# A change to a kernel

A Trainium2 kernel in raw Bass. Each change is traced through the code before it is run; then its result is given, and at the end why.

## The inputs

From the reference program:

~~~python
D_MODEL = 1024
BATCH = 1
SEQ = 256
DEPTH = 1
DEC_BATCH = 1
DEC_SEQ = 64
PAST_LEN = 256
CHUNK = 64
EPS = 1e-6
MLSTM_HEADS = 4
MLSTM_HEAD_DIM = D_MODEL // MLSTM_HEADS
MLSTM_WIDTH = MLSTM_HEADS * MLSTM_HEAD_DIM
CONV_W = 4
GMLP_GROUPS = 4
GMLP_WIDTH = D_MODEL
GMLP_GROUP_DIM = GMLP_WIDTH // GMLP_GROUPS
GMLP_CHUNK = 128
N_MEM = 256
MEM_HEADS = 4
MEM_HEAD_DIM = D_MODEL // MEM_HEADS
MEM_WIDTH = MEM_HEADS * MEM_HEAD_DIM
N_BRANCH = 3
N_GROUPS = 4
EXPERTS_PER_GROUP = 8
N_EXPERTS = N_GROUPS * EXPERTS_PER_GROUP
TOP_K = 2
D_EXPERT = 256
IN_COLS = 4 * MLSTM_WIDTH + 2 * MLSTM_HEADS + 2 * GMLP_WIDTH + MEM_WIDTH + N_BRANCH * D_MODEL
kernel_name = "hybrid_mlstm_gmlp_memattn_hmoe_step"
~~~

The reference program's inputs, by name, type and shape:

~~~text
x_prompt: float32 [1, 256, 1024]
x_sample: float32 [1, 64, 1024]
mem_prompt: float32 [1, 256, 1024]
cache_mem_k: float32 [1, 1, 256, 4, 256]
cache_mem_v: float32 [1, 1, 256, 4, 256]
state_mlstm_C: float32 [1, 1, 4, 256, 256]
state_mlstm_n: float32 [1, 1, 4, 256]
state_mlstm_m: float32 [1, 1, 4]
state_mlstm_conv: float32 [1, 1, 3, 2048]
norm_mix_g: float32 [1, 1024]
w_in: float32 [1, 1024, 10248]
mlstm_i_b: float32 [1, 4]
mlstm_f_b: float32 [1, 4]
mlstm_conv_w: float32 [1, 4, 2048]
mlstm_conv_b: float32 [1, 2048]
mlstm_norm_g: float32 [1, 1024]
gmlp_norm_g: float32 [1, 1024]
gmlp_norm_b: float32 [1, 1024]
gmlp_w_s: float32 [1, 4, 128, 128]
gmlp_b_s: float32 [1, 4, 128]
mem_norm_g: float32 [1, 1024]
w_mem_k: float32 [1, 1024, 1024]
w_mem_v: float32 [1, 1024, 1024]
w_br_mlstm: float32 [1, 1024, 1024]
w_br_gmlp: float32 [1, 1024, 1024]
w_br_mem: float32 [1, 1024, 1024]
w_out: float32 [1, 1024, 1024]
norm_moe_g: float32 [1, 1024]
w_router_group: float32 [1, 1024, 4]
b_router_group: float32 [1, 4]
w_router_expert: float32 [1, 1024, 32]
b_router_expert: float32 [1, 32]
w_exp_gate: float32 [1, 32, 1024, 256]
w_exp_up: float32 [1, 32, 1024, 256]
w_exp_down: float32 [1, 32, 256, 1024]
norm_final_g: float32 [1024]
~~~

## The kernel

This version passes the check below. Parts that the changes do not touch are left out, as marked.

~~~python
import numpy as np
from contextlib import ExitStack
import concourse.bass as bass
from concourse import mybir
FP32 = mybir.dt.float32
FP32R = mybir.dt.float32r
I32 = mybir.dt.int32
U32 = mybir.dt.uint32
ALU = mybir.AluOpType
ACT = mybir.ActivationFunctionType
AX = mybir.AxisListType
D = 1024
KC = D // 128
TP, TS = 256, 64
T = TP + TS
TILES = [(0, 128), (128, 128), (256, 64)]
H, HD = 4, 256
CW = 4
NMEM = 256
G, EPG, DE = 4, 8, 256
E = G * EPG
# ... lines 22 to 24 left out
RING = 2
UW = 2048
# ... lines 27 to 30 left out
SLOTS = 128
LEVELS = -(-T // SLOTS)
NS = 6
STREAM = []
for _x in range(E):
    STREAM += [(_x, "A"), (_x, "B")]
    if _x:
        STREAM += [(_x - 1, "D")]
# ... lines 39 to 45 stand in the diff
P_MIX, P_MEM, P_MOE, P_HN, P_CW, P_CB, P_ALL = 0, 8, 16, 24, 32, 96, 112
def make_steps():
    units, steps = [], []
    def step(kind, *args, ring="ms", eng="D", **kw):
        steps.append(dict(kind=kind, args=args, ring=ring, eng=eng, **kw))
# ... lines 51 to 55 left out
        for half in range(2):
# ... lines 57 to 159 left out
STEPS, UNITS = make_steps()
# ... lines 161 to 163 left out
_by_name = {}
# ... lines 165 to 172 left out
def build_kernel(nc, ins, outs):
    I, O = ins, outs
    ctx = ExitStack()
    with ctx:
        def sb(name, shape, dt=FP32):
            return ctx.enter_context(nc.sbuf_tensor(name, shape, dt))
        def sem(name):
            return ctx.enter_context(nc.semaphore(name))
        place = [0]
# ... lines 182 to 184 left out
        def rounded(name, off, *dims):
            return nc.alloc_sbuf_tensor_at(name, [128, *dims], FP32R, offset=ARENA_AT + 4 * off, align_bytes=32)
        def at(off, *dims):
            n = int(np.prod(dims))
            assert off + n <= ARENA, (off, n)
            v = arena[:, off:off + n]
            if len(dims) == 2:
                v = v.rearrange("p (a b) -> p a b", b=dims[1])
            elif len(dims) == 3:
                v = v.rearrange("p (a b c) -> p a b c", b=dims[1], c=dims[2])
            elif len(dims) == 4:
                v = v.rearrange("p (a b c d) -> p a b c d", b=dims[1], c=dims[2], d=dims[3])
            return v
# ... lines 198 to 203 left out
        XS = region(3 * D)
        xs_tm = at(XS, 3, D)
# ... lines 206 to 212 left out
        RING0 = region(RING * UW)
        ringw = at(RING0, RING, UW)
        SP0 = region(2 * 2 * UW)
# ... lines 216 to 236 left out
        B0 = place[0]
# ... lines 238 to 261 left out
        assert off[0] <= ARENA and off[0] - B0 >= 0, off[0]
        MIX0 = B0 + 3 * H * (HD + 2) + KC * T + 3 * HD + 2 * 2 * TS + 2 * 2 * (HD + 2)
        pair_v = rounded("pair_v", MIX0, KC, 2, TS)
        pair_gv = rounded("pair_gv", Q0 + 3 * D, KC, 2, TS)
        pair_mix = rounded("pair_mix", MIX0, KC, 2, TS)
        gm_g = at(BR0 + 2 * UW, D)
        y_tm = at(B0, 3, D)
        hnT = at(B0 + 2 * KC * T, KC, T)
# ... lines 270 to 278 stand in the diff
        lgT = at(SP0 + 3 * D, T)
# ... lines 280 to 286 stand in the diff
        pone_r = rounded("pone_r", off[0], 2, 3, G * GW)
        take(2, 3, G * GW)
# ... lines 289 to 291 left out
        key = take(3, G)
# ... lines 293 to 304 left out
        ident = sb("ident", [128, 128])
        iota = sb("iota", [128, E])
        slotno = sb("slotno", [128, SLOTS])
        iog = sb("iog", [128, 3, G])
        before = sb("before", [128, 128])
# ... lines 310 to 334 left out
        junk = sb("junk", [128, HD])
        nmx = sb("nmx", [128, H, 3])
        sume = sb("sume", [128, H, 3])
        rse = sb("rse", [128, H, 3])
        den = sb("den", [128, 2])
        bst = sb("bst", [128, 3, 12])
        bag = sb("bag", [128, 3, 2])
        gidx = sb("gidx", [128, 3, 8], U32)
        eidx = sb("eidx", [128, 3, 8], U32)
# ... lines 344 to 349 stand in the diff
        s_x, s_mem, s_par, s_par2, s_par3, s_ws = sem("x_loaded"), [sem("mem_loaded0"), sem("mem_loaded1")], sem("gate_params_loaded"), sem("rows_loaded"), sem("late_params_loaded"), sem("ws_loaded")
        s_const = sem("constants")
# ... lines 352 to 357 left out
        s_xs = sem("x_scaled")
        ready = {"pj": sem("pj_ready"), "ms": sem("ms_ready"), "hx": sem("hx_ready")}
        freed = {(r, e): sem(f"{r}_evacuated_{e}") for r in ("pj", "ms", "hx") for e in "AD"}
# ... lines 361 to 377 left out
        s_bs, s_spm = sem("spatial_bias_loaded"), sem("u_gated")
        s_gelu, s_pair, s_top = sem("gv_sample_gelu"), sem("sample_parts_paired"), sem("sample_high_copied")
# ... lines 380 to 386 stand in the diff
        s_xnh, s_xnl, s_mnh, s_mnl = sem("xn_high"), sem("xn_rest"), sem("mn_high"), sem("mn_rest")
        s_avh, s_hTh, s_hTl = sem("attention_high"), sem("heads_high"), sem("heads_rest")
# ... lines 389 to 395 stand in the diff
        m_ht, m_hth, m_htl = sem("moe_hT"), sem("moe_hT_high"), sem("moe_hT_rest")
        m_yh, m_yl = sem("moe_y_high"), sem("moe_y_rest")
        m_scatter, m_add = sem("scattered"), sem("residual_added")
        t_key = sem("level_keys")
        s_frs, s_fin, s_yout = sem("final_scale"), sem("y_final"), sem("y_out")
        block = ctx.enter_context(nc.Block())
        NPJ, NMS = len(_ring_steps["pj"]), len(_ring_steps["ms"])
        def done(*name):
            s = _by_name[name]
            return freed[s["ring"], s["eng"]], s["evacuated"]
        def until(engine, semaphore, value):
            if not isinstance(value, int) or value > 0:
                engine.wait_ge(semaphore, value)
# ... lines 409 to 413 left out
        def _(sp):
            for r0, name in ((P_MIX, "norm_mix_g"), (P_MEM, "mem_norm_g")):
                sp.dma_start(prows[r0:r0 + 8, :], I[name][0, :].rearrange("(c p) -> c p", p=128)).then_inc(s_gains, 16)
            for i in range(2):
                sp.dma_start(mem_tm[:, i, :], I["mem_prompt"][0, i * 128:(i + 1) * 128, :]).then_inc(s_mem[i], 16)
            def load_unit(lv, u):
                x, part = STREAM[u]
                if isinstance(lv, int) and u < NS:
                    if u == 0:
                        sp.wait_ge(*done("br", 0, 7))
                    elif u == 1:
                        sp.wait_ge(*done("gate", 1, 7))
                    elif u == 2:
# ... lines 427 to 437 stand in the diff
                        sp.dma_start(dst[:, k * D:(k + 1) * D], I["w_exp_down"][0, x, k * 128:(k + 1) * 128, :]).then_inc(m_full[u % NS], 16)
                else:
                    k0 = 0 if part == "A" else 4
                    for j, name in enumerate(("w_exp_gate", "w_exp_up")):
                        src = I[name][0, x].rearrange("(p k) n -> p k n", k=KC)[:, k0:k0 + 4, :]
                        sp.dma_start(dst[:, j * D:(j + 1) * D].rearrange("p (k n) -> p k n", n=DE), src).then_inc(m_full[u % NS], 16)
            for n, (name, col) in enumerate(UNITS):
                if n == RING:
                    for i, (t0, rows_) in enumerate(TILES):
                        src = I["x_prompt"][0, t0:t0 + rows_, :] if i < 2 else I["x_sample"][0, :, :]
                        sp.dma_start(x_tm[0:rows_, i, :], src).then_inc(s_x, 16)
                if n >= RING:
                    sp.wait_ge(u_lo, n - RING + 1)
                src = I[name][0, :, col:col + 256].rearrange("(k p) n -> p k n", p=128)
                sp.dma_start(ringw[:, n % RING, :].rearrange("p (k n) -> p k n", n=256), src).then_inc(unit_full[n % RING], 16)
# ... lines 453 to 458 left out
            sp.wait_ge(s_more, 1)
            need = sp.value_load(more[0:1, 0:1], min_val=0, max_val=LEVELS - 1)
# ... lines 461 to 465 left out
            for i, (t0, n) in enumerate(TILES):
                sp.wait_ge(s_fin, need * 3 + (i + 1))
                dst = O["y_prompt"][0, t0:t0 + n, :] if i < 2 else O["y_sample"][0]
                sp.dma_start(dst, y_tm[0:n, i, :]).then_inc(s_yout, 16)
            sp.wait_ge(s_yout, 48)
        @block.tensor
        def _(pe):
            mm, tr = nc.tensor.matmul, nc.tensor.transpose
# ... lines 474 to 485 left out
            for s in STEPS:
# ... lines 487 to 501 left out
                elif s["ring"] == "hx":
                    for e in "AD":
                        pe.wait_ge(freed["ms", e], _seen["ms", e])
                b = bank_of(s)
                if s["ring"] == "pj":
                    n = s["unit"]
                    if n:
                        pe.wait_ge(u_lo, n + 1)
# ... lines 510 to 524 left out
                elif kind in ("memk", "memv"):
# ... lines 526 to 528 left out
                    for k in range(KC):
                        if n == 0 and k == KC // 2:
                            pe.wait_ge(u_lo, 1)
# ... lines 532 to 551 left out
                elif kind == "xT":
                    i, half = a
                    n = TILES[i][1]
                    pe.wait_ge(s_xs, i + 1)
                    for j in range(4):
                        last = tr(b[:, j * 128:j * 128 + n], xs_tm[0:n, i, (4 * half + j) * 128:(4 * half + j + 1) * 128], ident[0:n, 0:n])
                elif kind == "memT":
                    i, half = a
# ... lines 560 to 562 left out
                elif kind == "gains":
                    pe.wait_ge(s_const, 1)
# ... lines 565 to 667 left out
                elif kind == "hT":
                    i, half = a
# ... lines 670 to 680 left out
                elif kind == "hnT":
                    c, = a
                    for j, i in enumerate(RES_ORDER[c // 2]):
                        t0, n = TILES[i]
                        pe.wait_ge(s_xs, 3 + 3 * (c // 2) + j + 1)
                        last = tr(b[:, t0:t0 + n], xs_tm[0:n, i, c * 128:(c + 1) * 128], ident[0:n, 0:n])
                elif kind == "lgt":
                    pe.wait_ge(s_lgT, 1)
                    for i, (t0, n) in enumerate(TILES):
                        last = tr(b[0:n, i * 128:i * 128 + 128], lgT[:, t0:t0 + n], ident[:, :])
                elif kind == "ranks":
                    pe.wait_ge(s_route, 1)
                    ohc = ohg.rearrange("p i g -> p (i g)")
                    mm(b[:, 0:3 * G], before[:, :], ohc, start=True, stop=False)
                    mm(b[:, G:3 * G], ones128[:, :], ohc[:, 0:2 * G], start=False, stop=False)
                    last = mm(b[:, 2 * G:3 * G], ones128[:, :], ohc[:, 0:G], start=False, stop=True)
                elif kind == "totals":
# ... lines 698 to 721 stand in the diff
                for g in range(G):
                    for part in range(2):
                        for i in range(3):
                            cs = slice(g * GW, (g + 1) * GW)
                            last = mm(ms[:, 0, cs], og[:, i, g, :], pone_r[:, part, i, cs],
                                      start=g + part + i == 0, stop=part + i == 3, skip_group_check=True)
                last.then_inc(m_comb, 1)
            def onehots_T(lv, g):
                if g >= 2:
                    pe.wait_ge(m_ohT, G * lv + g - 1)
                for i in range(3):
                    last = tr(ms[:, 2 + g % 2, i * 128:(i + 1) * 128], og_f[:, i, g, :], ident[:, :])
                last.then_inc(m_tr, 1)
            def gate_up(lv, x, part):
                u, g = AT[x, part], x // EPG
                k0 = 0
                if part == "A":
# ... lines 739 to 751 stand in the diff
                pe.wait_ge(m_hid, E * lv + x + 1)
                until(pe, m_htl, E * lv + x - 1)
                if x < 2:
                    pe.wait_ge(m_combined, lv + 1)
                for c in range(2):
                    last = tr(ms[:, x % 2, c * 128:c * 128 + 128], hid[:, x % 2, c * 128:c * 128 + 128], ident[:, :])
                last.then_inc(m_ht, 1)
            def down(lv, x):
                u, e = AT[x, "D"], x % EPG
                pe.wait_ge(m_lo, NU * lv + u + 1)
# ... lines 762 to 764 left out
                for half in range(2):
                    for c in range(2):
                        for m, (xp, wp) in enumerate(PARTS):
                            last = mm(pj[:, 2 + half, :], hidT[:, x % 2, xp, c, :], w_r[u % NS][:, wp, c * D + half * 512:c * D + half * 512 + 512],
                                      start=e == 0 and c + m == 0, stop=e == EPG - 1 and c == 1 and m == 2)
                last.then_inc(m_used, 1)
            def scatter(lv, g, k):
                o = OUTS_OF[g][k]
                i, half = o // 2, o % 2
                gg = G * lv + g
# ... lines 775 to 780 stand in the diff
                    pe.wait_ge(m_yl, 2 * gg + half + 1)
                for part in range(2):
# ... lines 783 to 793 stand in the diff
                    if x:
# ... lines 795 to 800 stand in the diff
                down(lv, E - 1)
                for o in range(6):
                    scatter(lv, G - 1, o)
            pe.wait_ge(*done("res", 3, 2))
# ... lines 805 to 807 left out
            need = pe.value_load(more[0:1, 0:1], min_val=0, max_val=LEVELS - 1)
            with pe.If(need >= 1):
# ... lines 810 to 813 left out
        def _(act):
# ... lines 815 to 828 left out
            def unit_first_part(n):
                act.wait_ge(unit_full[n % RING], 16 * (n // RING + 1))
                if n >= RING:
                    act.wait_ge(ready["pj"], _last_use[n - RING] + 1)
                af(unit_r[n % RING][:, 0, :], ringw[:, n % RING, :], ACT.Copy).then_inc(u_hi, 1)
            def first_unit_high(half, signal):
                cs = slice(half * (UW // 2), half * (UW // 2) + UW // 2)
                af(unit_r[0][:, 0, cs], ringw[:, 0, cs], ACT.Copy).then_inc(signal, 1)
            def memory_squares(i):
                af(xs_tm[:, i, :], mem_tm[:, i, :], ACT.Square, accum_out=ssx[:, 3 + i:4 + i]).then_inc(s_ss, 1)
# ... lines 839 to 847 stand in the diff
                af(g_, g_, ACT.Gelu_apprx_tanh).then_inc(s_gelu, 1)
            def silu(c):
# ... lines 850 to 852 left out
            for s in STEPS:
                kind, a = s["kind"], s["args"]
                mine = s["ring"] and s["eng"] == "A"
                if mine:
                    b, free = bank_of(s), freed[s["ring"], "A"]
                    act.wait_ge(ready[s["ring"]], s["at"] + 1)
# ... lines 859 to 864 left out
                elif kind == "xnorm":
                    act.wait_ge(s_x, 48)
                    for i, (t0, n) in enumerate(TILES):
                        af(xs_tm[0:n, i, :], x_tm[0:n, i, :], ACT.Square, accum_out=ssx[0:n, i:i + 1]).then_inc(s_ss, 1)
                    act.wait_ge(s_var, 2)
                    af(sd[:, 0:3], var[:, 0:3], ACT.Sqrt).then_inc(s_sd, 1)
                elif kind == "xT" and a[1] == 1:
# ... lines 872 to 874 left out
                    af(xn_r[:, 0, :, t0:t0 + n], xnT[:, :, t0:t0 + n], ACT.Copy).then_inc(s_xnh, 1)
                elif kind == "memT" and a[1] == 1:
# ... lines 877 to 881 left out
                    af(mn_r[:, 0, :, i * 128:i * 128 + 128], mnT[:, :, i * 128:i * 128 + 128], ACT.Copy).then_inc(s_mnh, 1)
# ... lines 883 to 902 left out
                elif kind in ("memk", "memv"):
# ... lines 904 to 906 left out
                    af(dst[:, a[1], a[0] * 256:a[0] * 256 + 256], b[:, 0:256], ACT.Copy, scale=rs[:, 3 + a[1]:4 + a[1]]).then_inc(free, 1)
                elif kind == "mq":
                    af(mqT[:, a[0], :], b[:, 0:T], ACT.Copy, scale=QSCALE).then_inc(free, 1)
# ... lines 910 to 918 left out
                elif kind == "av":
                    h, which = a
                    t0, n = (0, TP) if which == 0 else (TP, TS)
                    act.wait_ge(ready["ms"], s["at"] + 1)
                    af(br_r[:, 0, 2 * h:2 * h + 2, t0:t0 + n], bank_of(s)[:, 0:2 * n].rearrange("p (a t) -> p a t", t=n), ACT.Copy).then_inc(s_avh, 1)
# ... lines 924 to 944 left out
                elif kind == "v":
                    u, i = a
                    n = TILES[i][1]
                    if i == 2:
                        act.wait_ge(ready["pj"], s["at"] + 1)
                    af(v_tm[0:n, i, u, 0:HD], bank_of(s)[0:n, 0:HD], ACT.Copy).then_inc(s_top if i == 2 else free, 1)
                elif kind == "cvT":
                    af(cvs[:, a[0], :], b[0:48, 0:128], ACT.Copy).then_inc(free, 1)
# ... lines 953 to 961 left out
                elif kind == "c1" and a[1] == 0:
# ... lines 963 to 965 left out
                    af(c1p[:, dk, 0:HD + 1], b[:, 0:HD + 1], ACT.Copy).then_inc(free, 1)
# ... lines 967 to 979 left out
                elif kind == "gv":
                    u, i = a
                    n = TILES[i][1]
                    if i == 2:
                        act.wait_ge(ready["pj"], s["at"] + 1)
                        af(gv_tm[0:n, i, u * 256:u * 256 + 256], bank_of(s)[0:n, 0:256], ACT.Copy).then_inc(s_top, 1)
# ... lines 986 to 991 left out
                elif kind == "hT" and a[1] == 1:
# ... lines 993 to 997 left out
                    af(br_r[:, 0, :, t0:t0 + n], oT[:, :, t0:t0 + n], ACT.Copy).then_inc(s_hTh, 1)
                elif kind == "sp":
# ... lines 1000 to 1004 left out
                    af(u_r[:, 0, c, :], uT[:, c, :], ACT.Copy).then_inc(s_uh, 1)
                elif kind == "br" and a[0] == 1:
                    c = a[1]
                    if c == 0:
                        act.wait_ge(*done("br", 0, 7))
                        act.wait_ge(*done("sp", 7))
# ... lines 1011 to 1013 left out
                    af(mix_r[:, 0, c, :], mixT[:, c, :], ACT.Copy).then_inc(s_mixh, 1)
# ... lines 1015 to 1021 left out
                elif kind == "res":
                    u, i = a
                    n = TILES[i][1]
                    k = 3 * u + s["place"]
                    if k in (1, 4):
                        unit_high(0, k // 4)
                    if k == 0:
                        act.wait_ge(s_gvout, 16)
# ... lines 1030 to 1040 stand in the diff
                elif kind == "hnT" and a[0] % 2 == 0:
                    c, = a
                    af(hnT[:, c, :], b[:, 0:T], ACT.Copy).then_inc(free, 1)
                elif kind == "moe_norm":
                    act.wait_ge(s_var, 5)
# ... lines 1046 to 1054 stand in the diff
                    act.wait_ge(s_lgx, 1)
# ... lines 1056 to 1065 stand in the diff
                if x == 0:
                    act.wait_ge(m_combined, lv + 1)
                af(sgh[:, x % 2, :], pj[:, x % 2, 0:DE], ACT.Silu, scale=comb[:, x // EPG, EPG:EPG + 1]).then_inc(m_silu, 1)
            def hidden_high(lv, x):
                act.wait_ge(m_ht, E * lv + x + 1)
                if x >= 2:
                    act.wait_ge(m_used, NU * lv + AT[x - 2, "D"] + 1)
                af(hidT[:, x % 2, 0, :, :].rearrange("p a b -> p (a b)"), ms[:, x % 2, 0:DE], ACT.Copy).then_inc(m_hth, 1)
            def onehots_T(lv, g):
                act.wait_ge(m_tr, G * lv + g + 1)
                af(ohT[:, g, :], ms[:, 2 + g % 2, 0:384], ACT.Copy).then_inc(m_ohT, 1)
            def y_high(lv, g):
                act.wait_ge(m_used, NU * lv + AT[EPG * g + EPG - 1, "D"] + 1)
                until(act, m_scatter, 6 * (G * lv + g))
# ... lines 1080 to 1089 stand in the diff
                    if g and e == 1:
                        y_high(lv, g - 1)
                    if x + 1 < E:
# ... lines 1093 to 1098 stand in the diff
                    if x < E:
                        unit_high(lv, AT[x, "D"])
                y_high(lv, G - 1)
# ... lines 1102 to 1104 left out
                for k, o in enumerate(OUTS_OF[G - 1]):
                    i, half = o // 2, o % 2
                    n, cs = TILES[i][1], slice(half * 512, half * 512 + 512)
                    act.wait_ge(m_add, 6 * G * lv + (6 * (G - 1) + k + 1))
                    af(y_tm[0:n, i, cs], x_tm[0:n, i, cs], ACT.Square, scale=D ** -0.5, accum_out=ssx[0:n, 2 * i + half:2 * i + half + 1]).then_inc(s_ss, 1)
# ... lines 1110 to 1112 left out
            need = act.value_load(more[0:1, 0:1], min_val=0, max_val=LEVELS - 1)
            with act.If(need >= 1):
                with act.Fori(1, LEVELS) as lv:
# ... lines 1116 to 1123 stand in the diff
        @block.vector
        def _(dve):
            v = nc.vector
# ... lines 1127 to 1155 left out
            v.memset(var[:, :], 1.0)
            v.memset(sq[:, :, :], 1.0)
            v.memset(ssx[:, :], 1.0).then_inc(s_init, 1)
# ... lines 1159 to 1172 stand in the diff
            def rest(dst, x, high, count, value, signal):
                dve.wait_ge(count, value)
                v.tensor_tensor(dst, x, high, ALU.subtract).then_inc(signal, 1)
            def unit_rest(lv, u):
                dve.wait_ge(m_hi, NU * lv + u + 1)
                v.tensor_tensor(w_r[u % NS][:, 1, :], raw_w[u % NS], w_r[u % NS][:, 0, :], ALU.subtract).then_inc(m_lo, 1)
# ... lines 1179 to 1190 left out
            for s in STEPS:
                kind, a = s["kind"], s["args"]
                mine = s["ring"] and s["eng"] == "D"
                if (mine and kind != "router") or kind == "sc":
                    b, free = bank_of(s), freed[s["ring"], "D"]
                    dve.wait_ge(ready[s["ring"]], s["at"] + 1)
# ... lines 1197 to 1202 left out
                elif kind == "xnorm":
# ... lines 1204 to 1207 left out
                    for i, (t0, n) in enumerate(TILES):
                        v.tensor_scalar(xs_tm[0:n, i, :], x_tm[0:n, i, :], rs[0:n, i:i + 1], None, ALU.mult).then_inc(s_xs, 1)
                elif kind in ("xT", "memT"):
                    i, half = a
                    n = TILES[i][1]
                    dst, t0, p0 = {"xT": (xnT, TILES[i][0], P_MIX), "memT": (mnT, i * 128, P_MEM)}[kind]
                    gain = prT[:, p0 + 4 * half:p0 + 4 * half + 4].unsqueeze(2).to_broadcast([128, 4, n])
                    v.tensor_tensor(dst[:, 4 * half:4 * half + 4, t0:t0 + n], b.rearrange("p (a t) -> p a t", t=128)[:, :, 0:n], gain, ALU.mult).then_inc(free, 1)
# ... lines 1216 to 1326 left out
                elif kind == "c1" and a[1] == 1:
# ... lines 1328 to 1334 left out
                    if dk == 1 and h < 2:
                        dve.wait_ge(*done("c1", h, 1, 1))
                        v.tensor_copy(C0[:, h, :, HD:HD + 1], stT[:, 52 + 2 * h:54 + 2 * h].unsqueeze(2)).then_inc(s_c0n, 1)
# ... lines 1338 to 1345 left out
                elif kind == "hT":
                    i, half = a
# ... lines 1348 to 1356 left out
                elif kind in ("v", "gv") and a[1] == 2:
                    u = a[0]
                    x_ = v_tm[0:TS, 2, u, 0:HD] if kind == "v" else gv_tm[0:TS, 2, u * 256:u * 256 + 256]
                    dve.wait_ge(s_top, u + 1 if kind == "v" else u + 5)
                    v.tensor_tensor(x_, x_, b[TS:2 * TS, 0:256], ALU.add).then_inc(free, 1)
# ... lines 1362 to 1381 left out
                elif kind == "sp":
# ... lines 1383 to 1393 left out
                    dve.wait_ge(*done("sp", c))
# ... lines 1395 to 1412 left out
                elif kind == "res":
                    u, i = a
                    n = TILES[i][1]
                    x_ = x_tm[0:n, i, u * 256:u * 256 + 256]
                    if i == 2:
                        link(v.tensor_tensor(x_, x_, b[TS:2 * TS, 0:256], ALU.add))
                    v.tensor_tensor(x_, x_, b[0:n, 0:256], ALU.add).then_inc(free, 1)
                    if (u, i) == (0, 0):
                        dve.wait_ge(s_gm, 16)
                    dve.wait_ge(*done("res", u, i))
                    cs = slice(u * 256, u * 256 + 256)
                    v.tensor_tensor(xs_tm[0:n, i, cs], x_tm[0:n, i, cs], gm_g[0:n, cs], ALU.mult).then_inc(s_xs, 1)
                    if (u, i) == (0, 1):
# ... lines 1426 to 1433 stand in the diff
                elif kind == "moe_norm":
                    dve.wait_ge(s_ss, 5 + 12)
                    link(v.tensor_reduce(ssx[:, 20:23], sq[:, :, :], axis=AX.X, op=ALU.add))
                    v.tensor_scalar(var[:, 20:23], ssx[:, 20:23], 1.0 / D, EPS, ALU.mult, ALU.add).then_inc(s_var, 1)
                    refine(5, 20, 23)
                    dve.wait_ge(s_par3, 16 * 4)
# ... lines 1440 to 1445 stand in the diff
                    ins.then_inc(free, 1)
                    dve.wait_ge(*done("lgt"))
# ... lines 1448 to 1455 left out
                    dve.wait_ge(s_const, 2)
                    v.tensor_tensor(ohg, iog[:, :, :], gid.to_broadcast([128, 3, G]), ALU.is_equal).then_inc(s_route, 1)
# ... lines 1458 to 1466 left out
                    v.tensor_tensor(expo[:, :, G:G + 1], emax[:, :, 1:2], emax[:, :, 0:1], ALU.subtract).then_inc(s_lgx, 1)
                elif kind == "ranks":
                    ins = v.scalar_tensor_tensor(key, b[:, 0:3 * G].rearrange("p (i g) -> p i g", g=G), 1.0, ohg, ALU.add, ALU.mult)
# ... lines 1470 to 1478 stand in the diff
                    link(v.tensor_scalar(cnt[:, 1:2], cnt[:, 0:1], SLOTS + 0.5, None, ALU.is_ge))
                    for lv in range(2, LEVELS):
                        link(v.tensor_scalar(cnt[:, 2:3], cnt[:, 0:1], lv * SLOTS + 0.5, None, ALU.is_ge))
                        link(v.tensor_tensor(cnt[:, 1:2], cnt[:, 1:2], cnt[:, 2:3], ALU.add))
                    v.tensor_copy(more[:, :], cnt[:, 1:2]).then_inc(s_more, 1)
# ... lines 1484 to 1507 left out
                    v.tensor_tensor(pone_r[:, 1, :, :], weights, pone_r[:, 0, :, :], ALU.subtract).then_inc(s_pone, 1)
                if s["ring"] == "pj" and s["last"] and s["unit"] + RING < len(UNITS):
                    unit_second_part(s["unit"] + RING)
            def hidden(lv, x):
                dve.wait_ge(m_silu, E * lv + x + 1)
                until(dve, m_ht, E * lv + x - 1)
                v.scalar_tensor_tensor(hid[:, x % 2, :], pj[:, x % 2, DE:2 * DE], comb[:, x // EPG, x % EPG:x % EPG + 1], sgh[:, x % 2, :], ALU.mult, ALU.mult).then_inc(m_hid, 1)
            def hidden_rest(lv, x):
                dve.wait_ge(m_hth, E * lv + x + 1)
                v.tensor_tensor(hidT[:, x % 2, 1, :, :].rearrange("p a b -> p (a b)"), ms[:, x % 2, 0:DE], hidT[:, x % 2, 0, :, :].rearrange("p a b -> p (a b)"),
                                ALU.subtract).then_inc(m_htl, 1)
            def y_rest(lv, g):
                for half in range(2):
                    dve.wait_ge(m_yh, 2 * (G * lv + g) + half + 1)
                    cols_ = slice(half * 512, half * 512 + 512)
                    v.tensor_tensor(yo[:, 1, cols_], pj[:, 2 + half, :], yo[:, 0, cols_], ALU.subtract).then_inc(m_yl, 1)
            def add_result(lv, g, k):
                o = OUTS_OF[g][k]
                i, half = o // 2, o % 2
                n = TILES[i][1]
                dve.wait_ge(m_scatter, 6 * (G * lv + g) + k + 1)
# ... lines 1529 to 1534 stand in the diff
                v.tensor_copy(comb[:, :, :].rearrange("p g e -> p (g e)"), ms[:, 0, 0:G * GW]).then_inc(m_combined, 1)
                dve.wait_ge(m_combined, lv + 1)
                for x in range(1, E + 1):
                    g, e = x // EPG, x % EPG
                    hidden(lv, x - 1)
                    if g and e == 1:
# ... lines 1541 to 1546 stand in the diff
                    if x < E:
                        unit_rest(lv, AT[x, "D"])
                    if g and g < G and e >= 3:
# ... lines 1550 to 1562 left out
                for i, (t0, n) in enumerate(TILES):
                    v.scalar_tensor_tensor(y_tm[0:n, i, :], x_tm[0:n, i, :], rs[0:n, i:i + 1], nf_g[0:n, :], ALU.mult, ALU.mult).then_inc(s_fin, 1)
            level(0)
            dve.wait_ge(s_more, 1)
            need = dve.value_load(more[0:1, 0:1], min_val=0, max_val=LEVELS - 1)
            with dve.If(need >= 1):
                with dve.Fori(1, LEVELS) as lv:
# ... lines 1570 to 1581 stand in the diff
        @block.gpsimd
        def _(pool):
            g = nc.gpsimd
# ... lines 1585 to 1590 left out
            link(g.memset(ident[:, :], 0.0))
            g.affine_select(out=ident[:, :], in_=ident[:, :], compare_op=ALU.not_equal, fill=1.0, base=0, pattern=[[-1, 128]], channel_multiplier=1).then_inc(s_const, 1)
            g.memset(ones128[:, :], 1.0)
            g.memset(wrow[:, KC * (G + E):], 0.0).then_inc(s_wrz, 1)
            g.iota(iota[:, :], pattern=[[1, E]], base=0, channel_multiplier=0, allow_small_or_imprecise_dtypes=True)
# ... lines 1596 to 1601 stand in the diff
            g.affine_select(out=sel[0:H, :, :], in_=sel[0:H, :, :], compare_op=ALU.not_equal, fill=1.0, base=0, pattern=[[-1, H], [0, 128]], channel_multiplier=1).then_inc(s_const, 1)
            pool.wait_ge(s_const, 2)
            def pair_samples(dst, x_r):
                for part in range(2):
                    g.tensor_copy(dst[:, :, part, :], x_r[:, part, :, TP:T]).then_inc(s_pair, 1)
# ... lines 1607 to 1629 left out
            for s in STEPS:
                kind, a = s["kind"], s["args"]
                if kind == "bc":
                    h, = a
                    pool.wait_ge(s_wexp, h + 1)
                    for c0, n in ((0, 128), (256, 128), (384, 64)):
                        g.affine_select(out=wt[0:n, h, c0:c0 + n], in_=wt[0:n, h, c0:c0 + n], compare_op=ALU.is_ge, fill=0.0, base=0,
                                        pattern=[[1, n]], channel_multiplier=-1).then_inc(s_wt, 1)
                elif kind == "wsT":
                    pool.wait_ge(*done("wsT"))
                    g.affine_select(out=wsT[:, :, :], in_=wsT[:, :, :], compare_op=ALU.is_ge, fill=0.0, base=0,
                                    pattern=[[0, H], [1, 128]], channel_multiplier=-1).then_inc(s_wsT, 1)
# ... lines 1642 to 1678 left out
                elif kind == "c1" and a[2] == 1:
                    h, seq, _ = a
                    pool.wait_ge(*done("c1", h, seq, 1))
                    C, n, src, out = ((O["mlstm_C_prompt"], O["mlstm_n_prompt"], c1p, s_c1out), (O["mlstm_C_sample"], O["mlstm_n_sample"], c1s, s_s1out))[seq]
                    pool.dma_start(C[0, 0, h].rearrange("(k p) e -> p k e", p=128), src[:, :, 0:HD]).then_inc(out, 16)
# ... lines 1684 to 1697 stand in the diff
            pool.wait_ge(s_cvout, 32)
            pool.wait_ge(s_c1out, 32 * H)
# ... lines 1700 to 1723 left out
~~~

## The check

Each version is built for the chip and then run in the instruction-level simulator with its race detector on. The run must end, and the outputs must be finite and agree with the reference within bounds. A version can fail by a data race, a semaphore race, a deadlock, NaN or inf, wrong values, a read of memory that it has not written, or a refusal by the build. The simulator fills memory that was never written with NaN and refuses most reads of bytes that still belong to an earlier tile. The race detector takes semaphore waits and drains, with what follows from them, as order. Queue order serves between TensorE's matmuls and transposes, except in the row-tile case below; on another engine it does not order a compute instruction's write after an earlier compute instruction's read, whatever the distance. It also counts as data races, when nothing orders them, two engines on one PSUM bank and 32-partition quadrant, reads included; two matmuls from different row tiles of one tiling mode into one bank and quadrant; and two Pool instructions in which different Q7 cores both read or both write the same 16 partitions, the cores being counted from each operand's start partition. A wait on an engine's compute instruction covers its earlier compute instructions. Most reads of SBUF or PSUM bytes last written under another tensor's name are refused, padding included.

## Change 1, to the kernel above

~~~diff
--- before.py
+++ after.py
@@ -39,7 +39,7 @@
 STREAM += [(E - 1, "D")]
 NU = len(STREAM)
 AT = {what: u for u, what in enumerate(STREAM)}
-NQ = 2 * KC
+ROWS_AT = {5: 1, 9: 2, 17: 3}
 OUTS_OF = [(0, 1, 2, 3, 4, 5)] * (G - 1) + [(0, 2, 4, 1, 3, 5)]
 QK0, V0, O0, I0, F0, U0, GV0, MQ0, GATE0 = 0, 2048, 3072, 4096, 4100, 4104, 5128, 6152, 7176
 RES_ORDER = ((0, 1, 2), (0, 1, 2), (0, 1, 2), (2, 0, 1))
@@ -270,9 +270,6 @@
         SLOT_AT = (BR0, XN0, Q0, Q0 + 2 * UW, SP0 + 2 * UW, RING0)
         w_r = [rounded(f"w_r{k}", o, 2, UW) for k, o in enumerate(SLOT_AT)]
         raw_w = [at(o + UW, UW) for o in SLOT_AT]
-        hn_h = rounded("hn_h", SP0, 3, KC, 128)
-        hn_l = rounded("hn_l", RING0, 3, KC, 128)
-        hn_r = (hn_h, hn_l)
         yo = rounded("yo", SP0, 2, D)
         ohT = rounded("ohT", SP0 + 2 * D, G, 3 * 128)
         hid = at(SP0 + 2 * D + G * 384, 2, DE)
@@ -280,7 +277,8 @@
         hidT = rounded("hidT", XN0 + 2 * UW, 2, 2, 2, 128)
         sgh = at(Q0 + 4 * UW, 2, DE)
         assert Q0 + 4 * UW + 2 * DE <= B0
-        xg = rounded("xg", B0, KC, 2, G * SLOTS)
+        xrow = at(B0, G, D)
+        xg = [rounded(f"xg{k}", B0 + G * D + k * 2 * KC * SLOTS, KC, 2, SLOTS) for k in range(2)]
         og = rounded("og", B0 + 2 * KC * G * SLOTS, 3, G, SLOTS)
         og_f = at(B0 + 2 * KC * G * SLOTS, 3, G, SLOTS)
         off[0] = B0 + 2 * KC * G * SLOTS + 3 * G * SLOTS
@@ -344,6 +342,10 @@
         cnt = sb("cnt", [1, 8])
         comb = sb("comb", [128, G, GW])
         more = sb("more", [1, 1], I32)
+        tokf = sb("tokf", [128, 3, 2])
+        tokid = sb("tokid", [128, 3, 2], FP32R)
+        slot_token = sb("slot_token", [128, G], U32)
+        x_rows = nc.dram_tensor("x_rows", (T, D), FP32, kind="Internal").ap()
         pj = ctx.enter_context(nc.psum_tensor("pj", [128, 4, 512], FP32))
         ms = ctx.enter_context(nc.psum_tensor("ms", [128, 4, 512], FP32))
         BANKS = {"pj": pj, "ms": ms, "hx": ms}
@@ -380,7 +382,7 @@
         s_gng, s_gnd, s_gvout = sem("gn_loaded"), sem("gv_normed"), sem("gv_out")
         s_nfg, s_gm = sem("nf_g_loaded"), sem("moe_g_loaded")
         s_lgx, s_lge, s_route, s_pone = sem("router_arg"), sem("router_exp"), sem("routed"), sem("expert_weights_split")
-        s_hnh, s_hnl, s_hnz = sem("hn_high"), sem("hn_rest"), sem("hn_cleared")
+        s_tokid, s_rows = sem("token_numbers"), sem("x_rows_written")
         s_wrz, s_logits, s_lgT, s_more = sem("router_weights_cleared"), sem("logits_summed"), sem("logits_copied"), sem("levels_counted")
         u_hi, u_lo = sem("dense_unit_high"), sem("dense_unit_rest")
         u0_hi, u0_lo = sem("first_unit_half_high"), sem("first_unit_half_rest")
@@ -389,7 +391,8 @@
         s_uh, s_ul, s_mixh, s_mixl = sem("u_high"), sem("u_rest"), sem("mixture_high"), sem("mixture_rest")
         m_full = [sem(f"expert_unit_full{i}") for i in range(NS)]
         m_hi, m_lo, m_used = sem("unit_high"), sem("unit_rest"), sem("unit_used")
-        m_onehot, m_gather, m_xg = sem("token_onehots"), sem("gathered"), sem("x_copied")
+        m_onehot, m_slot, m_index = sem("token_onehots"), sem("slot_tokens_summed"), sem("slot_tokens_copied")
+        m_row, m_rowT, m_xgh, m_xgl = [sem(f"slot_rows_loaded{k}") for k in range(G)], sem("slot_rows_T"), sem("slot_x_high"), sem("slot_x_rest")
         m_comb, m_combined = sem("slot_weights_summed"), sem("slot_weights_copied")
         m_tr, m_ohT = sem("onehots_transposed"), sem("onehots_T_copied")
         m_silu, m_hid = sem("moe_silu"), sem("moe_hidden")
@@ -427,11 +430,15 @@
                         sp.wait_ge(*done("br", 1, 7))
                         sp.wait_ge(s_gvout, 16)
                     elif u == 4:
+                        for j, i in enumerate(RES_ORDER[3]):
+                            t0, n = TILES[i]
+                            sp.wait_ge(s_xs, 3 + 9 + j + 1)
+                            sp.dma_start(x_rows[t0:t0 + n, :], xs_tm[0:n, i, :]).then_inc(s_rows, 16)
                         sp.wait_ge(ready["pj"], NPJ)
+                    elif u == 5:
+                        sp.wait_ge(u_lo, len(UNITS))
                 else:
                     sp.wait_ge(m_used, NU * lv + u - NS + 1)
-                if u == NS - 1:
-                    sp.wait_ge(m_gather, NQ * (lv + 1))
                 dst = raw_w[u % NS]
                 if part == "D":
                     for k in range(2):
@@ -698,24 +705,29 @@
                     for i in range(3):
                         last = mm(b[:, 0:G], ones128[:, :], ohg[:, i, :], start=i == 0, stop=i == 2)
                 last.then_inc(ready[s["ring"]], 1)
-            gather_banks = (ms[:, 2, :], ms[:, 3, :], pj[:, 2, :], pj[:, 3, :])
-            def gather(lv):
+            def slot_tokens(lv):
                 until(pe, m_add, 6 * G * lv)
-                until(pe, m_yl, 2 * G * lv)
-                pe.wait_ge(s_hnh, 3 * lv + 6)
                 if isinstance(lv, int):
-                    pe.wait_ge(s_hnz, 2)
-                for q in range(NQ):
-                    c, part = q % KC, q // KC
-                    if q == KC:
-                        pe.wait_ge(s_hnl, 3 * lv + 6)
-                    if q >= 4:
-                        pe.wait_ge(m_xg, NQ * lv + q - 3)
+                    pe.wait_ge(s_tokid, 1)
+                for g in range(G):
+                    pe.wait_ge(m_onehot, G * lv + g + 1)
                     for i in range(3):
-                        if q == 0:
-                            pe.wait_ge(m_onehot, 3 * lv + i + 1)
-                        last = mm(gather_banks[q % 4], hn_r[part][:, i, c, :], og[:, i, :, :].rearrange("p g s -> p (g s)"), start=i == 0, stop=i == 2)
-                    last.then_inc(m_gather, 1)
+                        last = mm(ms[:, 3, 2 * g:2 * g + 2], og[:, i, g, :], tokid[:, i, :], start=i == 0, stop=i == 2)
+                    last.then_inc(m_slot, 1)
+            def slot_rows_T(lv, g):
+                if g == 0:
+                    until(pe, m_yl, 2 * G * lv)
+                elif g == 1:
+                    pe.wait_ge(m_ohT, G * lv + G)
+                elif g == 3:
+                    pe.wait_ge(m_add, 6 * G * lv + 6)
+                pe.wait_ge(m_row[g], 16 * lv + 16)
+                banks = pj if g == 0 else ms
+                cols_of = xrow[:, g, :].rearrange("s (p k) -> s k p", k=KC)
+                for half in range(2):
+                    for k in range(4):
+                        last = tr(banks[:, 2 + half, k * 128:(k + 1) * 128], cols_of[:, 4 * half + k, :], ident[:, :])
+                    last.then_inc(m_rowT, 1)
             def slot_weights(lv):
                 pe.wait_ge(s_pone, 1)
                 until(pe, m_htl, E * lv)
@@ -739,13 +751,13 @@
                     until(pe, m_hid, E * lv + x - 1)
                 else:
                     k0 = 4
-                if x == 0:
-                    pe.wait_ge(m_xg, NQ * lv + (NQ - 4 if part == "A" else NQ))
+                if x % EPG == 0:
+                    pe.wait_ge(m_xgl, 2 * (G * lv + g) + (1 if part == "A" else 2))
                 pe.wait_ge(m_lo, NU * lv + u + 1)
                 w = w_r[u % NS].rearrange("p a (h k n) -> p a k h n", h=2, n=DE)
                 for k in range(4):
                     for m, (xp, wp) in enumerate(PARTS):
-                        last = mm(pj[:, x % 2, :].rearrange("p (h n) -> p h n", h=2), xg[:, k0 + k, xp, g * SLOTS:(g + 1) * SLOTS], w[:, wp, k, :, :],
+                        last = mm(pj[:, x % 2, :].rearrange("p (h n) -> p h n", h=2), xg[g % 2][:, k0 + k, xp, :], w[:, wp, k, :, :],
                                   start=k0 + k + m == 0, stop=k0 + k == KC - 1 and m == 2)
                 last.then_inc(m_used, 1)
             def hidden_T(lv, x):
@@ -775,6 +787,8 @@
                 if k == 0:
                     pe.wait_ge(m_ohT, G * (lv + 1))
                     until(pe, m_add, 6 * gg)
+                    if g < 2:
+                        pe.wait_ge(m_xgl, 2 * (G * lv + g + 2) + 2)
                 elif k >= 2:
                     pe.wait_ge(m_add, 6 * gg + k - 1)
                 if k == 0 or half != OUTS_OF[g][k - 1] % 2:
@@ -783,11 +797,13 @@
                     last = mm(ms[:, 2 + k % 2, :], ohT[:, g, i * 128:(i + 1) * 128], yo[:, part, half * 512:half * 512 + 512], start=part == 0, stop=part == 1)
                 last.then_inc(m_scatter, 1)
             def level(lv):
-                gather(lv)
-                slot_weights(lv)
+                slot_tokens(lv)
+                slot_rows_T(lv, 0)
                 for x in range(E):
                     g, e = x // EPG, x % EPG
                     gate_up(lv, x, "A")
+                    if x == 0:
+                        slot_weights(lv)
                     if x:
                         hidden_T(lv, x - 1)
                     gate_up(lv, x, "B")
@@ -795,6 +811,8 @@
                         down(lv, x - 1)
                     if 1 <= x <= G:
                         onehots_T(lv, x - 1)
+                    if x in ROWS_AT:
+                        slot_rows_T(lv, ROWS_AT[x])
                     if g and e >= 2:
                         scatter(lv, g - 1, e - 2)
                 hidden_T(lv, E - 1)
@@ -839,9 +857,6 @@
             def unit_high(lv, u):
                 act.wait_ge(*loaded(lv, u))
                 af(w_r[u % NS][:, 0, :], raw_w[u % NS], ACT.Copy).then_inc(m_hi, 1)
-            def hn_high(i, p0, p1):
-                n = TILES[i][1]
-                af(hn_h[0:n, i, :, p0:p1], xs_tm[0:n, i, KC * p0:KC * p1].rearrange("t (p k) -> t k p", k=KC), ACT.Copy).then_inc(s_hnh, 1)
             def sample_gelu(u):
                 act.wait_ge(*done("gv", u, 2))
                 g_ = gv_tm[0:TS, 2, u * 256:u * 256 + 256]
@@ -1030,11 +1045,6 @@
                     if k == 9:
                         act.wait_ge(*done("hT", 2, 1))
                         af(sd[:, 23:24], var[:, 23:24], ACT.Sqrt)
-                    if u == 3:
-                        if k == 9:
-                            act.wait_ge(ready["pj"], _by_name["res", 2, 2]["at"] + 1)
-                            act.wait_ge(s_xs, 3 + 9)
-                        hn_high(i, 0, 96)
                     act.wait_ge(*done("res", u, i))
                     act.wait_ge(s_ss, 5 + k)
                     af(junk[0:n, :], x_tm[0:n, i, u * 256:(u + 1) * 256], ACT.Square, accum_out=sq[0:n, i, u:u + 1]).then_inc(s_ss, 1)
@@ -1046,9 +1056,6 @@
                     af(sd[:, 20:23], var[:, 20:23], ACT.Sqrt).then_inc(s_sd, 1)
                     act.wait_ge(s_logits, 1)
                     af(lgT, ms[:, 3, 0:T], ACT.Copy).then_inc(s_lgT, 1)
-                    act.wait_ge(s_xs, 3 + 12)
-                    for i in range(3):
-                        hn_high(i, 96, 128)
                     unit_high(0, 2)
                     unit_high(0, 3)
                 elif kind == "lgt":
@@ -1056,10 +1063,13 @@
                     af(expo.rearrange("p a b -> p (a b)"), expo.rearrange("p a b -> p (a b)"), ACT.Exp).then_inc(s_lge, 1)
                 if s["ring"] == "pj" and s["last"] and s["unit"] + RING < len(UNITS):
                     unit_first_part(s["unit"] + RING)
-            gather_banks = (ms[:, 2, :], ms[:, 3, :], pj[:, 2, :], pj[:, 3, :])
-            def x_copy(lv, q):
-                act.wait_ge(m_gather, NQ * lv + q + 1)
-                af(xg[:, q % KC, q // KC, :], gather_banks[q % 4], ACT.Copy).then_inc(m_xg, 1)
+            def slot_x_high(lv, g):
+                if g >= 2:
+                    act.wait_ge(m_used, NU * lv + AT[EPG * (g - 1) - 1, "B"] + 1)
+                banks = pj if g == 0 else ms
+                for half in range(2):
+                    act.wait_ge(m_rowT, 2 * (G * lv + g) + half + 1)
+                    af(xg[g % 2][:, 4 * half:4 * half + 4, 0, :], banks[:, 2 + half, :].rearrange("p (k s) -> p k s", s=SLOTS), ACT.Copy).then_inc(m_xgh, 1)
             def silu_gate(lv, x):
                 act.wait_ge(m_used, NU * lv + AT[x, "B"] + 1)
                 until(act, m_hid, E * lv + x - 1)
@@ -1080,10 +1090,8 @@
                 for half in range(2):
                     af(yo[:, 0, half * 512:half * 512 + 512], pj[:, 2 + half, :], ACT.Copy).then_inc(m_yh, 1)
             def level(lv):
-                for q in range(NQ):
-                    x_copy(lv, q)
-                for u in range(4, 5):
-                    unit_high(lv, u)
+                slot_x_high(lv, 0)
+                unit_high(lv, 4)
                 for x in range(1, E + 1):
                     g, e = x // EPG, x % EPG
                     silu_gate(lv, x - 1)
@@ -1093,6 +1101,8 @@
                         unit_high(lv, AT[x + 1, "A"])
                     if 2 <= x <= G + 1:
                         onehots_T(lv, x - 2)
+                    if x - 1 in ROWS_AT:
+                        slot_x_high(lv, ROWS_AT[x - 1])
                     hidden_high(lv, x - 1)
                     if x + 1 < E:
                         unit_high(lv, AT[x + 1, "B"])
@@ -1116,8 +1126,6 @@
                     with act.If(need >= lv):
                         act.wait_ge(m_scatter, 6 * G * lv)
                         act.wait_ge(s_fin, 3 * lv)
-                        for i in range(3):
-                            hn_high(i, 0, 128)
                         for u in range(4):
                             unit_high(lv, u)
                         level(lv)
@@ -1159,14 +1167,19 @@
             v.memset(onesr[:, :], 1.0)
             dve.wait_ge(s_init, 1)
             def token_onehots():
-                for i in range(3):
-                    v.tensor_tensor(og[:, i, :, :], slotno[:, :].unsqueeze(1).to_broadcast([128, G, SLOTS]),
-                                    key[:, i, :].unsqueeze(2).to_broadcast([128, G, SLOTS]), ALU.is_equal).then_inc(m_onehot, 1)
-            def hn_rest(i, p0, p1, value):
-                n = TILES[i][1]
-                dve.wait_ge(s_hnh, value)
-                v.tensor_tensor(hn_l[0:n, i, :, p0:p1], xs_tm[0:n, i, KC * p0:KC * p1].rearrange("t (p k) -> t k p", k=KC), hn_h[0:n, i, :, p0:p1],
-                                ALU.subtract).then_inc(s_hnl, 1)
+                for g in range(G):
+                    v.tensor_tensor(og[:, :, g, :], slotno[:, :].unsqueeze(1).to_broadcast([128, 3, SLOTS]),
+                                    key[:, :, g:g + 1].to_broadcast([128, 3, SLOTS]), ALU.is_equal).then_inc(m_onehot, 1)
+            def slot_indices(lv):
+                for g in range(G):
+                    dve.wait_ge(m_slot, G * lv + g + 1)
+                    v.tensor_copy(slot_token[:, g:g + 1], ms[:, 3, 2 * g:2 * g + 1]).then_inc(m_index, 1)
+            def slot_x_rest(lv, g):
+                banks = pj if g == 0 else ms
+                for half in range(2):
+                    dve.wait_ge(m_xgh, 2 * (G * lv + g) + half + 1)
+                    x_ = xg[g % 2][:, 4 * half:4 * half + 4, :, :]
+                    v.tensor_tensor(x_[:, :, 1, :], banks[:, 2 + half, :].rearrange("p (k s) -> p k s", s=SLOTS), x_[:, :, 0, :], ALU.subtract).then_inc(m_xgl, 1)
             def unit_second_part(n):
                 dve.wait_ge(u_hi, n + 1)
                 v.tensor_tensor(unit_r[n % RING][:, 1, :], ringw[:, n % RING, :], unit_r[n % RING][:, 0, :], ALU.subtract).then_inc(u_lo, 1)
@@ -1426,8 +1439,6 @@
                         unit_rest(0, 0)
                     elif (u, i) == (1, 1):
                         unit_rest(0, 1)
-                    if u == 3 and s["place"] < 2:
-                        hn_rest(i, 0, 96, s["place"] + 1)
                 elif kind == "hnT" and a[0] % 2:
                     c, = a
                     v.tensor_copy(hnT[:, c, :], b[:, 0:T]).then_inc(free, 1)
@@ -1440,6 +1451,8 @@
                 elif kind == "logits" and a[0] == KC - 1:
                     v.memset(lg[64:128, 2, :], 0.0)
                     link(v.memset(group8, -3.0e38))
+                    dve.wait_ge(s_const, 2)
+                    v.tensor_copy(tokid[:, :, :], tokf[:, :, :]).then_inc(s_tokid, 1)
                 elif kind == "lgt":
                     for i, (t0, n) in enumerate(TILES):
                         ins = v.scalar_tensor_tensor(lg[0:n, i, :], b[0:n, i * 128:i * 128 + G + E], rs[0:n, 20 + i:21 + i], wrb[0:n, :], ALU.mult, ALU.add)
@@ -1470,9 +1483,7 @@
                     ins.then_inc(free, 1)
                     dve.wait_ge(*done("ranks"))
                     token_onehots()
-                    hn_rest(RES_ORDER[3][2], 0, 96, 3)
-                    for i in range(3):
-                        hn_rest(i, 96, 128, 4 + i)
+                    slot_indices(0)
                 elif kind == "totals":
                     link(v.tensor_reduce(cnt[:, 0:1], b[0:1, 0:G], axis=AX.X, op=ALU.max))
                     v.tensor_copy(cnt[:, 3:4], cnt[:, 0:1]).then_inc(free, 1)
@@ -1529,6 +1540,7 @@
                 x_ = x_tm[0:n, i, half * 512:half * 512 + 512]
                 v.tensor_tensor(x_, x_, ms[0:n, 2 + k % 2, :], ALU.add).then_inc(m_add, 1)
             def level(lv):
+                slot_x_rest(lv, 0)
                 for u in range(2, 5):
                     unit_rest(lv, u)
                 dve.wait_ge(m_comb, lv + 1)
@@ -1541,6 +1553,8 @@
                         y_rest(lv, g - 1)
                     if x + 1 < E:
                         unit_rest(lv, AT[x + 1, "A"])
+                    if x - 1 in ROWS_AT:
+                        slot_x_rest(lv, ROWS_AT[x - 1])
                     hidden_rest(lv, x - 1)
                     if x + 1 < E:
                         unit_rest(lv, AT[x + 1, "B"])
@@ -1570,12 +1584,9 @@
                     with dve.If(need >= lv):
                         dve.wait_ge(m_scatter, 6 * G * lv)
                         v.tensor_scalar(key, key, -float(SLOTS), None, ALU.add).then_inc(t_key, 1)
-                        for part in hn_r:
-                            v.memset(part[64:128, 2, :, :].bitcast(FP32), 0.0)
                         dve.wait_ge(t_key, lv)
                         token_onehots()
-                        for i in range(3):
-                            hn_rest(i, 0, 128, 3 * lv + (4 + i))
+                        slot_indices(lv)
                         for u in range(2):
                             unit_rest(lv, u)
                         level(lv)
@@ -1596,6 +1607,7 @@
             g.iota(slotno[:, :], pattern=[[1, SLOTS]], base=1, channel_multiplier=0, allow_small_or_imprecise_dtypes=True)
             link(g.iota(iog[:, :, :], pattern=[[0, 3], [1, G]], base=0, channel_multiplier=0, allow_small_or_imprecise_dtypes=True))
             link(g.memset(iog[64:128, 2, :], -5.0))
+            g.iota(tokf[:, :, :], pattern=[[128, 3], [0, 2]], base=0, channel_multiplier=1, allow_small_or_imprecise_dtypes=True)
             link(g.memset(before[:, :], 1.0))
             g.affine_select(out=before[:, :], in_=before[:, :], compare_op=ALU.is_gt, fill=0.0, base=0, pattern=[[1, 128]], channel_multiplier=-1)
             link(g.memset(sel[0:H, :, :], 0.0))
@@ -1684,14 +1696,23 @@
                     pool.dma_start(n[0, 0, h].rearrange("(k p a) -> p k a", p=128, a=1), src[:, :, HD:HD + 1], allow_slow_non_contiguous=True).then_inc(out, 16)
                     if seq == 1 and h < 2:
                         load_state(h + 2)
-                elif kind == "res" and a == (3, 2):
-                    pool.wait_ge(ready["pj"], _by_name["res", 2, 2]["at"] + 1)
-                    g.memset(hn_h[64:128, 2, :, :].bitcast(FP32), 0.0).then_inc(s_hnz, 1)
-                    pool.wait_ge(u_lo, len(UNITS))
-                    g.memset(hn_l[64:128, 2, :, :].bitcast(FP32), 0.0).then_inc(s_hnz, 1)
                 elif kind == "u" and a[0] == 7:
                     pool.wait_ge(s_gnd, 3)
                     pool.dma_start(O["gmlp_v_sample"][0, 0], gv_tm[0:64, 2, :]).then_inc(s_gvout, 16)
+            def gather_rows(lv):
+                for k in range(G):
+                    pool.wait_ge(m_index, G * lv + k + 1)
+                    pool.indirect_dma_start(xrow[:, k, :], None, x_rows, bass.IndirectOffsetOnAxis(slot_token[:, k:k + 1], 0)).then_inc(m_row[k], 16)
+            pool.wait_ge(s_rows, 48)
+            pool.wait_ge(ready["pj"], NPJ)
+            gather_rows(0)
+            pool.wait_ge(s_more, 1)
+            need = pool.value_load(more[0:1, 0:1], min_val=0, max_val=LEVELS - 1)
+            with pool.If(need >= 1):
+                with pool.Fori(1, LEVELS) as lv:
+                    with pool.If(need >= lv):
+                        pool.wait_ge(s_fin, 3 * lv)
+                        gather_rows(lv)
             pool.wait_ge(s_nfg, 16)
             pool.wait_ge(s_mout, 32)
             pool.wait_ge(s_memout, 64)
~~~

### Trace

1. Hunks in order.
- `NQ` gives way to `ROWS_AT` (x = 5, 9, 17 for groups 1, 2, 3).
- `hn_h`, `hn_l` removed.
- `xrow` at B0 (4096 words), `xg[0]` at B0+4096, `xg[1]` at B0+6144.
- New `tokf`, `tokid` (FP32R), `slot_token` (U32), DRAM `x_rows`.
- Semaphores `s_tokid`, `s_rows`, `m_slot`, `m_index`, `m_row[0..3]`, `m_rowT`, `m_xgh`, `m_xgl` replace five old ones.
- SP: stores `xs_tm` to `x_rows` at u = 4; unit 5 waits on `u_lo` instead of `m_gather`.
- PE: `slot_tokens` into `ms` bank 3; `slot_rows_T` into banks 2, 3 of `pj` (g = 0) or `ms`.
- `gate_up` waits on `m_xgl`, reads `xg[g % 2]`; `scatter` gains an `m_xgl` wait.
- PE `level`: `slot_weights` moves behind the first `gate_up`.
- ACT: `hn_high` calls go; `slot_x_high` replaces `x_copy`.
- DVE: one-hots per group; `slot_indices`, `slot_x_rest`, the `tokid` copy; `hn_rest` goes.
- Pool: `iota` of `tokf`, `gather_rows` by indirect DMA, a level loop; two memsets go.

2. Space. 4096 + 2 × 2048 = 8192 words, and `og` starts at `2 * KC * G * SLOTS` = 8192, so the arena layout holds. The new `sb` tensors add tens of bytes per partition.

3. Token numbers. `tokf[p, i, :]` = 128 i + p, written by Pool before the `affine_select` that brings `s_const` to 2. DVE waits `s_const >= 2` and writes `tokid` under its own name; PE waits `s_tokid >= 1`. Tile 2, partitions 64 to 127, hold 320 to 383, past T = 320. Can they become an index? `iog[64:128, 2, :]` is -5, so `ohg` and `key` are 0 there, while `slotno` starts at 1. `og` is 0 on those rows and an empty slot yields index 0, a valid row.

4. `slot_tokens` against `slot_indices`, level 0. PE, for each g:
`pe.wait_ge(m_onehot, G * lv + g + 1)`, three times `mm(ms[:, 3, 2 * g:2 * g + 2], ...)`, then `m_slot` += 1.
DVE, after all four one-hots:
`dve.wait_ge(m_slot, G * lv + g + 1)`, then `v.tensor_copy(slot_token[:, g:g + 1], ms[:, 3, 2 * g:2 * g + 1])`.
- g = 0: PE writes columns 0:2, `m_slot` = 1, DVE reads column 0.
- g = 1: PE needs only `m_onehot >= 2` and writes columns 2:4.
- g = 2: `m_onehot >= 3`, columns 4:6. g = 3: `m_onehot >= 4`, columns 6:8, `m_slot` = 4.

All of these lie in bank 3 of `ms`, on all 128 partitions. Is DVE's read for g = 0 ordered with PE's writes for g = 1? Read after write would need `m_slot >= 2`; the read waits for 1. Write after read would need something that tells PE of DVE's read, such as a PE wait on `m_index` or on a later DVE increment. The only wait inside the loop is on `m_onehot`, and those increments belong to DVE instructions that precede `slot_indices`. `slot_tokens` is printed whole and has no other such wait. The Trainium skill, page "PSUM — Partial Sum Buffer", states that two engines on one bank and quadrant collide even at disjoint columns, and that guards must go by bank, not by address. The reads for g = 0, 1 and 2 are each unordered with the matmuls of later groups; only the read for g = 3, behind `m_slot >= 4`, is clear. This is a bank conflict on every schedule that reaches level 0.

5. Accumulation in that bank. Each group opens with `start=i == 0` and closes before the next opens, since PE matmuls complete in program order. The later start clears written-bits, not data, so the sums stay intact.

6. Is step 4 reached? DVE now blocks inside its `ranks` step until PE enters `level(0)`. PE's printed needs are `done("res", 3, 2)`, `s_tokid` (from the `logits` step) and `m_onehot`, all supplied before the block. Lines 805 to 807 and the head of PE's step loop are left out, so a PE wait on the evacuation of `totals` can be neither confirmed nor excluded. The printed lines form no cycle.

7. `x_rows`. SP waits `s_xs >= 13, 14, 15` for tiles 2, 0, 1 of `RES_ORDER[3]`. Three `xnorm` increments plus twelve `res` increments give 15, so each wait names that tile's last column block. Pool waits `s_rows >= 48`, the full count of three DMAs, and rows 0 to 319 are all written before any gather.

8. `xrow`. The gather for group k waits `m_index >= G * lv + k + 1`. That follows `m_slot`, hence every earlier PE read of the B0 region. Each group owns a semaphore, and PE waits `m_row[g] >= 16 * lv + 16`. For later levels Pool also waits `s_fin >= 3 * lv`, which puts the gather after the `y_tm` writes into the same bytes. An indirect DMA is issued from GpSimd and touches only DRAM and SBUF, which is legal.

9. Removed `m_gather` wait. Unit 5 lands at RING0+UW, `ringw` slot 1. `u_lo >= len(UNITS)` follows DVE's last read of `ringw`, which itself follows ACT's read through `u_hi`. `hn_l` no longer lives there, so this wait suffices.

10. Transpose banks.
- g = 0, `pj` banks 2, 3: behind `done("res", 3, 2)`, later behind `m_yl`. ACT reads a half after `m_rowT`, DVE the same half after `m_xgh`. The next writer, `down(0)`, comes after `gate_up(0, "B")` has waited `m_xgl >= 2`.
- `onehots_T` at x = 2 writes `ms` bank 3; the `m_xgl` wait at x = 0 is on a DVE instruction later than `slot_indices`, which covers those reads.
- g = 1 at x = 5 waits `m_ohT >= 4`, given by ACT at its x = 5 once `m_tr` = 4 from PE's x = 4.
- g = 2 at x = 9 has no wait of its own; `gate_up(8, "B")` waited `m_xgl >= 4`, the last read of group 1's banks.
- `scatter(0, 0)` at x = 10 waits `m_xgl >= 6`. The last scatter of group 0 is at x = 15; g = 3 at x = 17 waits `m_add >= 6`. `scatter(1, 0)` at x = 18 waits `m_xgl >= 8`.

Every hand-over here has its line.

11. `xg` reuse. Group 2 overwrites `xg[0]` after `m_used >= AT[7, "B"] + 1`, the last reader of group 0; group 3 overwrites `xg[1]` after `AT[15, "B"] + 1`. Both parts are written under the tensor's name before `m_xgl` releases PE. The column order `s (p k) -> s k p` matches the weights' `(p k) n -> p k n`.

12. `slot_weights`. DVE reaches its `m_comb` wait after `slot_x_rest(0)` and `unit_rest` 2 to 4. PE's `gate_up(0, "A")` needs `m_xgl >= 1` and `m_lo >= 1`, both earlier, so `m_comb` arrives. ACT's `silu_gate(0)` still waits on `m_combined`.

13. Build. On a two-column FP32R matmul output, and on a float-to-U32 copy out of PSUM, the Trainium skill does not say; these stay open. The semaphore count grows by six, and the total cannot be formed from the printed lines.

14. Weighing. The conflict of step 4 on `ms` bank 3 is certain and comes at the very start of level 0, before the first gather is consumed. A deadlock (step 6) or a build refusal (step 13) would come earlier, but neither follows from a printed line. The forecast is a data race between PE's `slot_tokens` matmuls and DVE's `slot_indices` reads.

Verdict before the run: it fails with a data race (chance of passing: 6 in 100).

### Result

The version failed with a data race.

~~~text
PsumBankConflict: PSUM bank conflict (core 0): DVE READ(ms) and the earlier PE WRITE(ms) both use PSUM bank 7, partitions 0-31, and nothing orders them: the earlier instruction is PE instruction #3637 and engine DVE is only synchronized with PE instructions through #3634.
Prior Instruction I-5315 :  PE Matmult out=[dt.float32@ms_set+1538:[[2048, 128], [1, 2]]] in=[dt.float32r@tokid_set+4:[[6, 128], [1, 2]], dt.float32r@og_71_set+1152:[[1536, 128], [1, 128]]] start_tensor_calc=False stop_tensor_calc=True tile_size=(128, 128) tile_position=(0, 0)  update:S[slot_tokens_summed]++1
Current Instruction I-12151 : DVE TensorCopy wait:S[slot_tokens_summed]>=1 out=[dt.uint32@slot_token_set:[[4, 128], [1, 1]]] in=[dt.float32@ms_set+1536:[[2048, 128], [1, 1]]]  update:S[slot_tokens_copied]++1
~~~

## Trying a fix

Step 4 found this. PE #3637 is the last matmul for g = 1, its output at offset 1538, `ms` columns 2:4; the DVE copy at offset 1536 waits only `slot_tokens_summed` >= 1, which covers PE through #3634. The copies must wait for all four groups; holding each PE group for `m_index` would also serve, with more hand-overs.

~~~diff
--- before.py
+++ after.py
@@ -1172,6 +1172,6 @@
                                     key[:, :, g:g + 1].to_broadcast([128, 3, SLOTS]), ALU.is_equal).then_inc(m_onehot, 1)
             def slot_indices(lv):
+                dve.wait_ge(m_slot, G * (lv + 1))
                 for g in range(G):
-                    dve.wait_ge(m_slot, G * lv + g + 1)
                     v.tensor_copy(slot_token[:, g:g + 1], ms[:, 3, 2 * g:2 * g + 1]).then_inc(m_index, 1)
             def slot_x_rest(lv, g):
~~~

All four DVE reads now follow the last matmul of `slot_tokens`, and the next writer of the bank, `onehots_T`, comes after an `m_xgl` wait that covers them. PE needs only `m_onehot` inside the loop, so the full count brings no cycle. The run reached these matmuls before `totals` was evacuated, so PE does not wait for it there. What remains is code never yet run: the indirect gather, the strided transposes and the later levels. Chance of passing: 77 in 100.

The patched version passed the check.

The run confirms that one wait for all four groups orders the bank and that the levels it reached end without deadlock; it does not show which levels those were, and the patched version was not run on a chip. The patch cures the fault and keeps the whole change. It gives up the overlap of the first index copies and gathers with the later groups' matmuls. That PE does not wait for `totals` there rests on the runs, not on a printed line.

## Why change 1 failed

The rule, from the message and from the Trainium skill, page "PSUM — Partial Sum Buffer": two engines on one bank and quadrant need order, even at disjoint columns.

Before the change, `gather` gave each result a whole bank of `gather_banks[q % 4]`, and `pe.wait_ge(m_xg, NQ * lv + q - 3)` held the next write to that bank until ACT had copied it.

By that page a chip would raise `PSUM_COLLISION` and could read wrong row indices whenever the two accesses overlap in time (not run).

The trace in hindsight. Step 4 decided it, and its first pair, the read for g = 0 against the matmuls for g = 1, is the pair reported.

The results settle two doubts: level 0 is reached and left without deadlock (step 6), and the build accepts the two-column matmul and the copy into U32 (step 13). The trace named no second fault, and the patched version passed.

One step rested on left-out lines. Step 10 put `pj` banks 2, 3 behind `done("res", 3, 2)`, although `RES_ORDER[3]` makes tile 2 the first of three and `bank_of` is not printed; the `m_onehot` waits cover DVE's later `res` reads.

To carry over. When a change packs several small matmul results into columns of one PSUM bank and signals after each, check whether the reader starts while later matmuls still write that bank. Either the reader waits for the last of those writes, or each later write waits for the reads already released, or the early result gets a bank (or a 32-partition quadrant) of its own.
